# A change to a kernel

A Trainium2 kernel in Tile. Each change is traced through the code before it is run; then its result is given, and at the end why.

## The inputs

From the reference program:

~~~python
D_MODEL = 2048
BATCH = 1
SEQ = 512
DEPTH = 1
CHUNK = 64
MEM_TOKENS = 256
NORM_EPS = 1e-6
GDN_HEAD_DIM = 128
GDN_WIDTH = D_MODEL // 2
GDN_HEADS = GDN_WIDTH // GDN_HEAD_DIM
GDN_CONV = 4
GDN_COLS = 4 * GDN_WIDTH + 2 * GDN_HEADS
RWKV_HEAD_DIM = 64
RWKV_WIDTH = D_MODEL - GDN_WIDTH
RWKV_HEADS = RWKV_WIDTH // RWKV_HEAD_DIM
RWKV_DECAY_RANK = 64
RWKV_AAA_RANK = 64
RWKV_GATE_RANK = 160
RWKV_GN_EPS = 64e-5
RWKV_COLS = 3 * RWKV_WIDTH + RWKV_DECAY_RANK + RWKV_AAA_RANK + RWKV_GATE_RANK
IN_PROJ_COLS = GDN_COLS + RWKV_COLS
XA_HEADS = 4
XA_HEAD_DIM = D_MODEL // XA_HEADS
D_FF = 4 * D_MODEL
kernel_name = "hybrid_gdn_rwkv7_xattn_block"
~~~

The reference program's inputs, by name, type and shape:

~~~text
x: float32 [1, 512, 2048]
mem: float32 [1, 256, 2048]
norm_mix: float32 [1, 2048]
w_in: float32 [1, 2048, 7472]
gdn_conv_w: float32 [1, 4, 3072]
gdn_A_log: float32 [1, 8]
gdn_dt_bias: float32 [1, 8]
gdn_norm_w: float32 [1, 128]
rwkv_mu: float32 [1, 3360]
rwkv_w0: float32 [1, 1024]
rwkv_w2: float32 [1, 64, 1024]
rwkv_a0: float32 [1, 1024]
rwkv_a2: float32 [1, 64, 1024]
rwkv_g2: float32 [1, 160, 1024]
rwkv_k_k: float32 [1, 1024]
rwkv_k_a: float32 [1, 1024]
rwkv_r_k: float32 [1, 16, 64]
rwkv_ln_w: float32 [1, 1024]
rwkv_ln_b: float32 [1, 1024]
w_out: float32 [1, 2048, 2048]
norm_xattn: float32 [1, 2048]
norm_mem: float32 [1, 2048]
xattn_wq: float32 [1, 2048, 2048]
xattn_wk: float32 [1, 2048, 2048]
xattn_wv: float32 [1, 2048, 2048]
xattn_wo: float32 [1, 2048, 2048]
norm_mlp: float32 [1, 2048]
mlp_w_up: float32 [1, 2048, 8192]
mlp_w_down: float32 [1, 8192, 2048]
norm_final: float32 [2048]
~~~

## The kernel

This version passes the check below. Parts that the changes do not touch are left out, as marked.

~~~python
import math
from contextlib import ExitStack
import numpy as np
import concourse.bass as bass
import concourse.tile as tile
from concourse import mybir
F32 = mybir.dt.float32
F32R = mybir.dt.float32r
AF = mybir.ActivationFunctionType
ALU = mybir.AluOpType
AX = mybir.AxisListType
PSUM = bass.MemoryType.PSUM
DRAM = bass.MemoryType.DRAM
P = 128
T = 512
M = 256
KD = 16
GH = 8
NIN = 59
C = math.exp(-0.5)
CST = {}
_off = 0
for _n, _w in (("ident", 128), ("ones", 128), ("bones", 128), ("mA", 128),
               ("lv64", 2 * 64), ("lv128", 3 * 128), ("sneg", 128), ("mbias", 128),
# ... lines 25 to 30 left out
for _n, _w in (("norm_mix", 16), ("norm_xattn", 16), ("norm_mem", 16), ("norm_mlp", 16),
# ... lines 32 to 37 left out
def constants():
# ... lines 39 to 43 left out
    put("ident", np.eye(P))
    put("ones", 1.0)
# ... lines 46 to 54 left out
    put("lv64", np.concatenate([np.tile(level(64, 16 << l), (2, 1)) for l in range(2)], 1))
    put("lv128", np.concatenate([level(128, 16 << l) for l in range(3)], 1))
# ... lines 57 to 60 left out
def build(tc, I, out):
    nc = tc.nc
    V, S, GP, PE = nc.vector, nc.scalar, nc.gpsimd, nc.tensor
    es = ExitStack()
    pc = es.enter_context(tc.tile_pool(name="pc", bufs=1))
    pd = es.enter_context(tc.tile_pool(name="pd", bufs=1, space=DRAM))
    ps = es.enter_context(tc.tile_pool(name="ps", bufs=1, space=PSUM))
    pw = es.enter_context(tc.tile_pool(name="pw", bufs=1))
    pa = es.enter_context(tc.tile_pool(name="pa", bufs=1))
    pq_cm = tc.tile_pool(name="pq", bufs=1)
    pq = pq_cm.__enter__()
    prm = pc.tile([P, NPRM], F32, name="prm")
    nc.sync.dma_start(prm, I["prm"])
    NC0 = 256
    cst0 = pc.tile([P, NC0], F32, name="cst0")
    nc.sync.dma_start(cst0, I["cst"][:, 0:NC0])
    cst = pq.tile([P, NCST - NC0], F32, name="cst")
    nc.sync.dma_start(cst, I["cst"][:, NC0:])
    def K(name):
        o, w = CST[name]
        return cst0[:, o:o + w] if o < NC0 else cst[:, o - NC0:o - NC0 + w]
    def col(name, i=0):
        o, w = PRM[name]
        return prm[:, o + i:o + i + 1]
    def cols(name):
        o, w = PRM[name]
        return prm[:, o:o + w]
    ident, ones, bones = K("ident"), K("ones"), K("bones")
    def cbias(v, nm):
        t = pc.tile([P, 1], F32, name=f"cb_{nm}")
        V.memset(t, float(v))
        return t
    b_eps6 = cbias(1e-6, "e6")
# ... lines 94 to 101 stand in the diff
        S.activation(o, x, AF.Ln, bias=eps, scale=scale)
        if bias is None:
            S.activation(o, o, AF.Exp, scale=-0.5)
        else:
            S.activation(o, o, AF.Exp, scale=-0.5, bias=bias)
    def split(src, hi, lo, gain=None):
        if gain is None:
            S.copy(hi, src)
            V.tensor_tensor(out=lo, in0=src, in1=hi.bitcast(F32), op=ALU.subtract)
        else:
            S.activation(hi, src, AF.Copy, scale=gain)
            V.scalar_tensor_tensor(out=lo, in0=src, scalar=gain, in1=hi.bitcast(F32),
                                   op0=ALU.mult, op1=ALU.subtract)
    NWR, NWS, NY = 3, 2, 6
    wcnt = [0]
    def wload(src):
        wcnt[0] += 1
        raw = pw.tile([P, 1024], F32, tag="wraw", name=f"wraw{wcnt[0]}", bufs=NWR)
        nc.sync.dma_start(raw if len(src.shape) == 2 else raw.rearrange("p (a b) -> p a b", b=P), src)
        hi = pw.tile([P, 1024], F32R, tag="whi", name=f"whi{wcnt[0]}", bufs=NWS)
# ... lines 122 to 136 stand in the diff
    KQd = [pd.tile([P, 1024], F32, name=f"kqd{i}", tag=f"kqd{i}") for i in range(16)]
    VOd = [pd.tile([P, 8, 512], F32, name=f"vod{i}", tag=f"vod{i}") for i in range(4)]
    rstd = pc.tile([P, T], F32, name="rstd")
    pm_cm = tc.tile_pool(name="pm", bufs=1)
    pm = pm_cm.__enter__()
    cnt = [0]
    def tl(tag, w=512, bufs=1, dt=F32, pool=None):
        cnt[0] += 1
        return (pool or pm).tile([P, w], dt, tag=tag, name=f"{tag}_{cnt[0]}", bufs=bufs)
# ... lines 146 to 151 stand in the diff
    for k in range(KD):
        if k == 8:
            pre.append(wload(I["w_in"][0][:, 1024:2048]))
        xr = tl(("gq", "gk", "gv", "gz")[k % 4])
        nc.sync.dma_start(xr, I["xT"][:, k, :])
        hi, lo = act_tile(f"xhi{k}"), act_tile(f"xlo{k}")
        split(xr, hi, lo, col("norm_mix", k))
        xhi.append(hi)
        xlo.append(lo)
        if k == 0:
            S.activation(acc, xr, AF.Square)
        else:
# ... lines 164 to 172 stand in the diff
    hw0, ha0, hka = dp[:, 27:35], dp[:, 35:43], dp[:, 43:51]
    for o, n in ((hw0, "w0"), (ha0, "a0"), (hka, "ka")):
        V.tensor_scalar(out=o, in0=cols(n), scalar1=0.5, scalar2=None, op0=ALU.mult)
    hgnw = dp[:, 148:149]
    V.tensor_scalar(out=hgnw, in0=col("gnw"), scalar1=0.5, scalar2=None, op0=ALU.mult)
    hconv = dp[:, 51:147]
    V.tensor_scalar(out=hconv, in0=cols("conv"), scalar1=0.5, scalar2=None, op0=ALU.mult)
    nA = dp[:, 147:148]
# ... lines 181 to 200 stand in the diff
    shiftmix(0, 0, wa)
    S.activation(wa[0:64, :], wa[0:64, :], AF.Tanh)
    shiftmix(1, 1, sg1)
    S.activation(sg1, sg1, AF.Tanh, scale=0.5)
    V.tensor_scalar(out=sg1, in0=sg1, scalar1=0.5, scalar2=0.5, op0=ALU.mult, op1=ALU.add)
    shiftmix(2, 2, y2)
    S.activation(y2[0:32, :], y2[0:32, :], AF.Tanh, scale=0.5)
    V.tensor_scalar(out=y2[0:32, :], in0=y2[0:32, :], scalar1=0.5, scalar2=0.5,
                    op0=ALU.mult, op1=ALU.add)
    R = tl("gE")
    V.memset(R, 0.0)
    g8 = slice(32, 40)
    b8 = slice(64, 72)
    x_, e_ = short(), short()
    V.tensor_scalar(out=x_[g8, :], in0=y2[g8, :], scalar1=col("dtb")[g8, :], scalar2=None, op0=ALU.add)
    V.scalar_tensor_tensor(out=e_[g8, :], in0=x_[g8, :], scalar=-1.0, in1=x_[g8, :],
                           op0=ALU.mult, op1=ALU.min)
    S.activation(e_[g8, :], e_[g8, :], AF.Exp)
    S.activation(e_[g8, :], e_[g8, :], AF.Ln, bias=b_one[g8, :])
    V.scalar_tensor_tensor(out=x_[g8, :], in0=x_[g8, :], scalar=0.0, in1=e_[g8, :],
                           op0=ALU.max, op1=ALU.add)
    V.tensor_scalar(out=x_[g8, :], in0=x_[g8, :], scalar1=nA[g8, :], scalar2=None, op0=ALU.mult)
    rs128 = tl("E2")
    V.memset(rs128[g8, :], 1.0)
    for c in range(4):
        V.memset(rs128[g8, c * P:c * P + 1], 0.0)
    V.tensor_tensor_scan(out=R[g8, :], data0=rs128[g8, :], data1=x_[g8, :], initial=0.0,
                         op0=ALU.mult, op1=ALU.add)
    R3 = R.rearrange("p (c t) -> p c t", t=P)
    tail = tl("kp")
    t3 = tail.rearrange("p (c t) -> p c t", t=P)
    V.tensor_tensor(out=t3[g8], in0=R3[g8, :, P - 1:P].broadcast_to([8, 4, P]),
                    in1=R3[g8], op=ALU.subtract)
    S.activation(R[96:104, :], tail[g8, :], AF.Exp)
    S.activation(R[b8, :], y2[b8, :], AF.Tanh, scale=0.5)
    V.tensor_scalar(out=R[b8, :], in0=R[b8, :], scalar1=0.5, scalar2=0.5, op0=ALU.mult, op1=ALU.add)
# ... lines 237 to 243 stand in the diff
    hA, hB = slice(0, 64), slice(64, 128)
    WTz = pq.tile([P, 8, P], F32, name="WTz")
# ... lines 246 to 267 stand in the diff
    bg = {}
    def views(z, n):
        full = z.rearrange("(g s) -> g s", s=n * n + n)[:, 0:n * n].rearrange("g (r c) -> r g c", c=n)
        blk = z.rearrange("(q u) -> q u", u=16 * n + 16)[:, 0:16 * n].rearrange(
            "q (r c) -> q r c", c=n)[:, :, 0:16]
        return full, blk
    for n in (64, 128):
        for t in ("T", "U"):
            size = NB[n] * (n * n + n)
            z = pd.tile([size], F32, name=f"bg{n}{t}", tag=f"bg{n}{t}")
            zr = z.rearrange("(r c) -> r c", r=130 if n == 64 else 129)
            for r0 in range(0, zr.shape[0], P):
# ... lines 280 to 286 stand in the diff
        nd = pd.tile([NB[n] * (n * n + n)], F32, name=f"nd{nm}", tag=f"nd{nm}")
        full, blk = views(nd, n)
        store(full)
        s1, s2 = short(512, sh), short(512, sh)
        q = lambda a: a[0:np_].rearrange("p (a b) -> p a b", b=16)
        D, Td, Ud = q(s1[:, 0:256]), q(s1[:, 256:512]), q(s2[:, 0:256])
        nc.scalar.dma_start(D, blk)
        GP.memset(s1[0:np_, 256:512], 0.0)
        GP.memset(s1[0:np_, 256:512:17], 1.0)
        for j in range(15):
            m = 15 - j
            t = s2[0:np_, 256:256 + m * (j + 1)].rearrange("p (a b) -> p a b", b=j + 1)
            GP.tensor_tensor(out=t, in0=D[:, j, j + 1:16].unsqueeze(2).broadcast_to([np_, m, j + 1]),
# ... lines 300 to 306 stand in the diff
            full, blk = views(z, n)
            nc.scalar.dma_start(blk, b)
            if half:
                nc.scalar.dma_start(v(dst)[hA], full[:, 0:8, :])
# ... lines 311 to 316 stand in the diff
            mk = masks[:, l * n:(l + 1) * n].unsqueeze(1).broadcast_to([P, nb, n])
            X = tl(tags[0])
            px = psb(f"{nm}x{l}", mx)
# ... lines 320 to 325 stand in the diff
                p1 = psb(f"{nm}t{l}", mx)
                for c in range(nb):
                    for r in rows:
                        mm(v(p1)[r, c, :], v(Tt)[r, c, :], v(X)[r, c, :])
# ... lines 330 to 351 stand in the diff
        tw = short()
        S.activation(tw, pW, AF.Tanh, scale=0.5, bias=hw0[:, j:j + 1])
        V.tensor_scalar(out=tw, in0=tw, scalar1=-0.5 * C, scalar2=-0.5 * C, op0=ALU.mult, op1=ALU.add)
        Lg = short()
        V.tensor_tensor_scan(out=Lg, data0=K("rst64"), data1=tw, initial=0.0, op0=ALU.mult, op1=ALU.add)
        E1 = pm.tile([P, 8, 65], F32, tag="E1", name=f"E1_{j}", bufs=1)
        V.memset(E1[:, :, 0:1], 1.0)
        S.activation(E1[:, :, 1:65], c3(Lg), AF.Exp)
        E2 = tl("E2")
# ... lines 361 to 376 stand in the diff
        kE = short()
        V.scalar_tensor_tensor(out=kE, in0=kk, scalar=0.5, in1=E2, op0=ALU.mult, op1=ALU.mult)
        AR = pm.tile([P, 8, 2, 64], F32, tag="AR", name=f"AR{j}", bufs=1)
        V.tensor_tensor(out=AR[:, :, 1, :], in0=c3(r_), in1=E1[:, :, 1:65], op=ALU.mult)
        V.scalar_tensor_tensor(out=AR[:, :, 0, :], in0=c3(kk), scalar=-1.0, in1=E1[:, :, 0:64],
                               op0=ALU.mult, op1=ALU.mult)
        for h, a, b in ((hA, 0, 1), (hB, 1, 0)):
            V.scalar_tensor_tensor(out=BK[h, :, a, :], in0=c3(tA)[h], scalar=1.0, in1=c3(kE)[h],
                                   op0=ALU.add, op1=ALU.mult)
            V.tensor_tensor(out=BK[h, :, b, :], in0=c3(kp)[h], in1=c3(E2)[h], op=ALU.mult)
        rk = short()
# ... lines 388 to 393 stand in the diff
        V.tensor_tensor(out=bon, in0=pb, in1=v_, op=ALU.mult)
        flat = lambda a: a.rearrange("p a b -> p (a b)")
        G = []
        for h, nm in ((hA, "A"), (hB, "B")):
            g = pm.tile([P, 8, P], F32, tag=f"G{nm}", name=f"G{nm}{j}", bufs=1)
            for q in range(2):
                pg = psb(f"pg{nm}{j}_{q}")
                for c in range(4):
                    mm(pg[:, c * P:(c + 1) * P], flat(BK[h, q * 4 + c]), flat(AR[h, q * 4 + c]))
                V.tensor_tensor(out=g[:, q * 4:q * 4 + 4, :], in0=pg.rearrange("p (c t) -> p c t", t=P),
                                in1=K("mA").unsqueeze(1).broadcast_to([P, 4, P]), op=ALU.mult)
            G.append(g)
        GA, GB = G
# ... lines 407 to 422 stand in the diff
        for c in range(8):
            for a, b in cross:
                mm(pv[b, CS[c]], v_[a, CS[c]], ident[a, a])
        UV = pm.tile([P, 2, 512], F32, tag="BK", name=f"UV{j}", bufs=1)
        U, VV = UV[:, 0], UV[:, 1]
        S.copy(VV, pv)
        for c in range(8):
            for a, b in heads:
# ... lines 431 to 436 stand in the diff
                mm(pak[b, CS[c]], (GA if a == hB else GB)[a, c, 0:64], VV[a, CS[c]])
        AkV = tl("tA")
        S.copy(AkV, pak)
        for c in range(7):
            for a, b in cross:
                mm(pkv[b, CS[c]], Kt[a, CS[c]], VV[a, CS[c]])
        Qs = tl("Qs")
        V.tensor_tensor(out=c3(Qs)[:, 1:8], in0=c3(pkv)[:, 0:7],
                        in1=lam[:, 0:7].unsqueeze(2).broadcast_to([P, 7, 64]), op=ALU.mult)
        pov = psb(f"pov{j}")
        for c in range(8):
            for a, b in cross:
# ... lines 449 to 455 stand in the diff
                mm(pu[b, CS[c]], Tt[a, c, :], AkV[a, CS[c]])
        V.tensor_copy(U, pu)
        for c in range(1, 8):
            for a, b in heads:
# ... lines 460 to 470 stand in the diff
            if c > 0:
                V.scalar_tensor_tensor(out=Qs[:, nx], in0=Qs[:, CS[c]], scalar=lm, in1=Qs[:, nx],
# ... lines 473 to 481 stand in the diff
                mm(po[b, CS[c]], U[a, CS[c]], (GA if b == hA else GB)[a, c, 64:128], start=c == 7, stop=False)
        for c in range(1, 8):
            for a, b in heads:
# ... lines 485 to 502 stand in the diff
        V.tensor_tensor(out=cen, in0=pg, in1=cen, op=ALU.mult)
        nc.scalar.dma_start(mixd[8 + j], cen)
# ... lines 505 to 512 stand in the diff
            S.activation(a, y[:, 0:512], AF.Copy, scale=cv(0))
            for i in range(1, 4):
                V.scalar_tensor_tensor(out=a, in0=y[:, i:i + 512], scalar=cv(i), in1=a,
                                       op0=ALU.mult, op1=ALU.add)
            t = gsh()
            S.activation(t, a, AF.Tanh)
            o = tl(("gq", "gk", "gv")[s])
# ... lines 520 to 525 stand in the diff
        zs = tl("gz")
        V.scalar_tensor_tensor(out=zs, in0=zt, scalar=1.0, in1=z, op0=ALU.add, op1=ALU.mult)
        c3 = lambda a: a.rearrange("p (c t) -> p c t", t=P)
        nrm = []
# ... lines 530 to 535 stand in the diff
            rsq(rn, pn, 1.0, b_eps6, bias)
            xn = tl(("gkn", "gqn")[len(nrm)])
# ... lines 538 to 546 stand in the diff
        V.tensor_copy(eg.unsqueeze(2), c3(EG)[:, :, P - 1:P])
        for c in range(4):
            cs = slice(c * P, (c + 1) * P)
            V.scalar_tensor_tensor(out=E[:, cs], in0=E[:, cs], scalar=RT[:, c, 0, h:h + 1],
                                   in1=K("mbias"), op0=ALU.subtract, op1=ALU.min)
        S.activation(E, E, AF.Exp)
        Es = tl("gEs")
        GP.tensor_tensor(out=c3(Es), in0=c3(E), in1=K("sneg").unsqueeze(1).broadcast_to([P, 4, P]), op=ALU.mult)
        kb = tl("gk")
        V.tensor_tensor(out=kb, in0=kn, in1=B, op=ALU.mult)
# ... lines 557 to 562 stand in the diff
            mm(pkk[:, cs], kn[:, cs], kb[:, cs])
        for c in range(4):
            cs = slice(c * P, (c + 1) * P)
            mm(pqk[:, cs], kn[:, cs], qn[:, cs])
# ... lines 567 to 585 stand in the diff
            r1 = vb[:, cs]
            if c > 0:
                p1 = psb(f"gs1_{h}_{c}", "scg", 1)
# ... lines 589 to 597 stand in the diff
            mm(p3[:, 0:P], kt[:, cs], vns[:, cs])
            nx = slice((c + 1) * P, (c + 2) * P)
            if c == 0:
                S.copy(Ss[:, nx], p3[:, 0:P])
# ... lines 602 to 607 stand in the diff
            mm(po[:, cs], vns[:, cs], Aq[:, cs], start=True, stop=c == 0)
            if c > 0:
                mm(po[:, cs], Ss[:, cs], qd[:, cs], start=False, stop=True)
        o = gsh()
# ... lines 612 to 617 stand in the diff
        rsq(rs, pn, 1.0 / 128, b_eps6)
        V.tensor_tensor(out=o, in0=o, in1=rs, op=ALU.mult)
# ... lines 620 to 630 stand in the diff
    def btile(nm):
        return pl.tile([P, 512], F32R, tag="actb", name=nm, bufs=32)
    def sl2(w=512):
# ... lines 634 to 670 stand in the diff
            wh, wl = wload(I["wqT"][n][:, g * 1024:(g + 1) * 1024])
            pt = psb(f"kq{n}_{g}", "mm", 2)
            for hh in range(2):
                o = pt[:, hh * M:(hh + 1) * M]
                for d in range(4):
                    k = g * 8 + hh * 4 + d
                    sl = slice((hh * 4 + d) * P, (hh * 4 + d + 1) * P)
                    mm(o, wh[:, sl], khi[k], start=(d == 0), stop=False)
                    mm(o, wh[:, sl], klo[k], start=False, stop=False)
                    mm(o, wl[:, sl], khi[k], start=False, stop=(d == 3))
            ev = sl2()
            S.copy(ev, pt)
            nc.scalar.dma_start(KQd[n][:, g * 512:(g + 1) * 512], ev)
        r = sl2()
        nc.sync.dma_start(r, mixd[n])
        hi, lo = btile(f"oh{n}"), btile(f"ol{n}")
# ... lines 687 to 693 stand in the diff
            for q in range(2):
                wh, wl = wload(I["wo"][g, h][:, q * 1024:(q + 1) * 1024])
                for mt in range(2):
                    for e in range(2):
                        d = q * 2 + e
                        sl = slice(e * 512, e * 512 + 512)
                        vh = vhi[h * 4 + d][:, mt * P:(mt + 1) * P]
                        vl = vlo[h * 4 + d][:, mt * P:(mt + 1) * P]
                        mm(pts[mt], vh, wh[:, sl], start=(d == 0), stop=False)
                        mm(pts[mt], vh, wl[:, sl], start=False, stop=False)
                        mm(pts[mt], vl, wh[:, sl], start=False, stop=(d == 3))
            for mt in range(2):
                ev = sl2()
                S.copy(ev, pts[mt])
                nc.scalar.dma_start(VOd[g][:, h * 2 + mt, :], ev)
    def finish(n, acc):
        if n == 0:
            S.activation(acc, hres[n], AF.Square)
        else:
            sq = sl2()
            S.activation(sq, hres[n], AF.Square)
            V.tensor_tensor(out=acc, in0=acc, in1=sq, op=ALU.add)
    acc = pl.tile([P, T], F32, tag="acc", name="acc1", bufs=1)
    hh_, hl_ = [], []
    for n in range(KD):
        xr = sl2()
        nc.sync.dma_start(xr, I["xT"][:, n, :])
        pt = psb(f"op{n}", "mm", 2)
        gemm(pt, I["w_out"][n], KD, oh, ol)
        V.tensor_tensor(out=hres[n], in0=pt, in1=xr, op=ALU.add)
        hi, lo = act_tile(f"hh{n}"), act_tile(f"hl{n}")
        split(hres[n], hi, lo, col("norm_xattn", n))
        hh_.append(hi)
        hl_.append(lo)
        finish(n, acc)
    pcol = psb("pcol")
    for t in range(4):
        mm(pcol[:, t:t + 1], acc[:, t * P:(t + 1) * P], ones[:, 0:1])
    rcol = pc.tile([P, 4], F32, name="rcol")
    rsq(rcol, pcol[:, 0:4], 1.0 / 2048, b_eps6)
    V.tensor_scalar(out=rcol, in0=rcol, scalar1=512.0 ** -0.5, scalar2=None, op0=ALU.mult)
    nrcol = pc.tile([P, 4], F32, name="nrcol")
    V.tensor_scalar(out=nrcol, in0=rcol, scalar1=-1.0, scalar2=None, op0=ALU.mult)
    phi = [btile(f"phi{m}") for m in range(8)]
    plo = [btile(f"plo{m}") for m in range(8)]
    for g in range(2):
        pts = [psb(f"sc{g}_{t}", ("mm", "mm", "mg", "mg")[t]) for t in range(4)]
        for n2 in range(8):
            cnt[0] += 1
            raw = pw.tile([P, 1024], F32, tag="wraw", name=f"kqr{cnt[0]}", bufs=NWR)
            for i in range(2):
                nc.sync.dma_start(raw[:, i * 512:(i + 1) * 512], KQd[2 * n2 + i][:, g * 512:(g + 1) * 512])
            wh = pw.tile([P, 1024], F32R, tag="whi", name=f"kqh{cnt[0]}", bufs=NWS)
            wl = pw.tile([P, 1024], F32R, tag="wlo", name=f"kql{cnt[0]}", bufs=NWS)
            split(raw, wh, wl)
            for i in range(2):
                n = 2 * n2 + i
# ... lines 751 to 756 left out
        ptr = [[None] * 2 for _ in range(2)]
        probs = []
        for t in range(4):
            for e in range(2):
                s = pts[t][:, e * M:(e + 1) * M]
                mx = pl.tile([P, 1], F32, tag="mx1", name=f"mx{g}_{t}_{e}", bufs=4)
                V.tensor_reduce(out=mx, in_=s, axis=AX.X, op=ALU.max)
                nb = pl.tile([P, 1], F32, tag="nb1", name=f"nb{g}_{t}_{e}", bufs=4)
                V.tensor_tensor(out=nb, in0=mx, in1=nrcol[:, t:t + 1], op=ALU.mult)
                pr = pl.tile([P, 512], F32, tag="actb", name=f"pr{g}_{t}_{e}", bufs=32)[:, 0:M]
                sm = pl.tile([P, 1], F32, tag="sm1", name=f"sm{g}_{t}_{e}", bufs=4)
                S.activation(pr, s, AF.Exp, bias=nb, scale=rcol[:, t:t + 1], accum_out=sm)
                V.reciprocal(out=sm, in_=sm)
                V.tensor_scalar(out=pr, in0=pr, scalar1=sm, scalar2=None, op0=ALU.mult)
                probs.append(pr)
        for e in range(2):
            for mt in range(2):
                pt = psb(f"ptr{g}_{e}_{mt}")
                for t in range(4):
                    PE.transpose(pt[:, t * P:(t + 1) * P], probs[t * 2 + e][:, mt * P:(mt + 1) * P], ident)
                kk = (g * 2 + e) * 2 + mt
                S.copy(phi[kk], pt)
                V.tensor_tensor(out=plo[kk], in0=pt, in1=phi[kk].bitcast(F32), op=ALU.subtract)
    acc = pl.tile([P, T], F32, tag="acc", name="acc2", bufs=1)
    nh_, nl_ = [], []
    for n in range(KD):
        pt = psb(f"at{n}", "mm", 2)
        gemm(pt, VOd[n // 4][:, :, (n % 4) * P:(n % 4 + 1) * P], 8, phi, plo)
        V.tensor_tensor(out=hres[n], in0=hres[n], in1=pt, op=ALU.add)
        hi, lo = act_tile(f"nh{n}"), act_tile(f"nl{n}")
        split(hres[n], hi, lo, col("norm_mlp", n))
        nh_.append(hi)
        nl_.append(lo)
        finish(n, acc)
    pt = psb("pss2")
    mm(pt, ones, acc)
    rsq(rstd, pt, 1.0 / 2048, b_eps6)
    for e in range(8):
        uh, ul = [], []
        for i in range(8):
            pt = psb(f"up{e}_{i}", "mm", 2)
            gemm(pt, I["w_up"][e * 8 + i], KD, nh_, nl_)
            r = sl2()
            S.activation(r, pt, AF.Relu)
            V.tensor_tensor(out=r, in0=r, in1=rstd, op=ALU.mult)
            V.tensor_tensor(out=r, in0=r, in1=r, op=ALU.mult)
            hi, lo = btile(f"uh{e}_{i}"), btile(f"ul{e}_{i}")
            split(r, hi, lo)
            uh.append(hi)
            ul.append(lo)
        for n in range(KD):
            pt = psb(f"dn{e}_{n}", "mm", 2)
            gemm(pt, I["w_dn"][e, n], 8, uh, ul)
            V.tensor_tensor(out=hres[n], in0=hres[n], in1=pt, op=ALU.add)
    acc = pl.tile([P, T], F32, tag="acc", name="acc3", bufs=1)
    for n in range(KD):
        finish(n, acc)
    pt = psb("pss3")
    mm(pt, ones, acc)
    rsq(rstd, pt, 1.0 / 2048, b_eps6)
    for n in range(KD):
        o = sl2()
        V.scalar_tensor_tensor(out=o, in0=hres[n], scalar=col("norm_final", n), in1=rstd,
# ... lines 820 to 822 left out
def layout(inputs):
# ... lines 824 to 828 left out
    d["xT"] = np.ascontiguousarray(a["x"][0].T.reshape(16, P, T).transpose(1, 0, 2))
    d["memT"] = np.ascontiguousarray(a["mem"][0].T.reshape(16, P, M).transpose(1, 0, 2))
# ... lines 831 to 834 left out
    w = a["w_in"][0]
# ... lines 836 to 841 left out
    for j in range(8):
        s = slice(j * P, (j + 1) * P)
        blocks += [w[:, r0:][:, s], w[:, r0 + GW:][:, s], w[:, r0 + 2 * GW:][:, s]]
        blocks += [w[:, i * GW:][:, s] for i in range(4)]
    d["w_in"] = tiles(np.concatenate(blocks, 1))
    prm = np.zeros((P, NPRM), f)
    def put(name, arr, rows=slice(0, P)):
        o, n = PRM[name]
        prm[rows, o:o + n] = arr
    cols = lambda v: v.reshape(-1, P).T
    for n in ("norm_mix", "norm_xattn", "norm_mem", "norm_mlp"):
# ... lines 853 to 862 left out
    put("mu", mt.T)
# ... lines 864 to 870 left out
    put("dtb", a["gdn_dt_bias"][0].reshape(8, 1), slice(32, 40))
    put("alog", a["gdn_A_log"][0].reshape(8, 1), slice(32, 40))
# ... lines 873 to 879 left out
    d["wk"] = tiles(a["xattn_wk"][0])
    d["wv"] = tiles(a["xattn_wv"][0])
    d["wqT"] = tiles(np.ascontiguousarray(a["xattn_wq"][0].T))
# ... lines 883 to 890 left out
def kernel(**inputs):
    import concourse.bacc as bacc
    from concourse.bass_utils import run_bass_kernel_spmd
    arrays = layout(inputs)
    nc = bacc.Bacc("TRN2", target_bir_lowering=False, num_devices=1)
    aps = {n: nc.dram_tensor(f"in_{n}", v.shape, mybir.dt.from_np(v.dtype), kind="ExternalInput").ap()
           for n, v in arrays.items()}
    out = nc.dram_tensor("out_0_dram", (16, P, T), F32, kind="ExternalOutput").ap()
# ... lines 899 to 902 left out
    return np.ascontiguousarray(y.reshape(2048, T).T).reshape(1, T, 2048)
~~~

## The check

Each version is built for the chip and then run in the instruction-level simulator with its race detector on. The run must end, and the outputs must be finite and agree with the reference within bounds. A version can fail by a data race, a semaphore race, a deadlock, NaN or inf, wrong values, a read of memory that it has not written, or a refusal by the build. The simulator fills memory that was never written with NaN and refuses most reads of bytes that still belong to an earlier tile. Tile gives a tile its slot at its first write; tiles of one tag take their slots in the order in which the code first writes them, while other ready work may be reordered; a deadlock over slots is found when the kernel is built. The race detector takes semaphore waits and drains, with what follows from them, as order. Queue order serves between TensorE's matmuls and transposes, except in the row-tile case below; on another engine it does not order a compute instruction's write after an earlier compute instruction's read, whatever the distance. It also counts as data races, when nothing orders them, two engines on one PSUM bank and 32-partition quadrant, reads included; two matmuls from different row tiles of one tiling mode into one bank and quadrant; and two Pool instructions in which different Q7 cores both read or both write the same 16 partitions, the cores being counted from each operand's start partition. A wait on an engine's compute instruction covers its earlier compute instructions. Most reads of SBUF or PSUM bytes last written under another tensor's name are refused, padding included.

## Change 1, to the kernel above

~~~diff
--- before.py
+++ after.py
@@ -94,8 +94,19 @@
     b_gn = cbias(64e-5, "gn")
     b_one = cbias(1.0, "one")
     b_lq = cbias(-0.5 * math.log(128.0), "lq")
+    pet = [0.0]
     def mm(o, l, r, start=True, stop=True):
         PE.matmul(o, l, r, start=start, stop=stop)
+        n, rows = o.free_size(), l.partition_size()
+        if l.dtype == F32R:
+            pet[0] += n * 0.417 + 13.3
+        elif rows < 128 and n < 128:
+            pet[0] += 62
+        else:
+            pet[0] += 2 * max(n * 0.833 + 6, 105)
+    def tr(o, i, idn):
+        PE.transpose(o, i, idn)
+        pet[0] += 110 if i.partition_size() > 64 else 62
     def psb(nm, tag="mx", bufs=2):
         return ps.tile([P, 512], F32, tag=tag, name=nm, bufs=bufs)
     def rsq(o, x, scale, eps, bias=None):
@@ -122,15 +133,21 @@
         lo = pw.tile([P, 1024], F32R, tag="wlo", name=f"wlo{wcnt[0]}", bufs=NWS)
         split(raw, hi, lo)
         return hi, lo
-    def gemm(pt, wsrc, nk, hi, lo, pre=()):
+    def gemm(*a, **k):
+        for _ in gemm_steps(*a, **k):
+            pass
+    def gemm_steps(pt, wsrc, nk, hi, lo, pre=()):
         for h in range(nk // 8):
             wh, wl = pre[h] if h < len(pre) else wload(wsrc[:, h * 1024:(h + 1) * 1024] if nk > 8 else wsrc)
             for kk in range(8):
                 k = h * 8 + kk
                 sl = slice(kk * P, (kk + 1) * P)
                 mm(pt, wh[:, sl], hi[k], start=(k == 0), stop=False)
+                yield
                 mm(pt, wh[:, sl], lo[k], start=False, stop=False)
+                yield
                 mm(pt, wl[:, sl], hi[k], start=False, stop=(k == nk - 1))
+                yield
     def act_tile(nm, dt=F32R):
         return pa.tile([P, 512], dt, tag="act", name=nm, bufs=32)
     mixd = [pd.tile([P, T], F32, name=f"mixd{i}", tag=f"mixd{i}") for i in range(16)]
@@ -146,6 +163,8 @@
     NSH = {"sr": 2, "st": 2, "sg": 3}
     def short(w=512, t="sr"):
         return tl(t, 512, NSH[t])[:, 0:w]
+    manual = tc.manual_schedule(engines={mybir.EngineType.PE})
+    manual.__enter__()
     xhi, xlo = [], []
     acc = tl("r")
     pre = [wload(I["w_in"][0][:, 0:1024])]
@@ -164,9 +183,10 @@
             sq = short()
             S.activation(sq, xr, AF.Square)
             GP.tensor_tensor(out=acc, in0=acc, in1=sq, op=ALU.add)
-    pt = psb("pss")
-    mm(pt, ones, acc)
-    rsq(rstd, pt, 1.0 / 2048, b_eps6)
+    def input_norm():
+        pt = psb("pss")
+        mm(pt, ones, acc)
+        rsq(rstd, pt, 1.0 / 2048, b_eps6)
     dp = pq.tile([P, 149], F32, name="dp")
     omu = dp[:, 0:27]
     V.tensor_scalar(out=omu, in0=cols("mu"), scalar1=-1.0, scalar2=1.0, op0=ALU.mult, op1=ALU.add)
@@ -181,20 +201,28 @@
     S.activation(nA, col("alog"), AF.Exp)
     V.tensor_scalar(out=nA, in0=nA, scalar1=-1.0, scalar2=None, op0=ALU.mult)
     ys = {}
+    ytime = {}
     def inproj(n):
         pt = psb(f"py{n}", "mm", 2)
-        gemm(pt, I["w_in"][n], KD, xhi, xlo, pre if n == 0 else ())
+        yield from gemm_steps(pt, I["w_in"][n], KD, xhi, xlo, pre if n == 0 else ())
         y = tl("y", 515, NY)
         GP.memset(y[:, 0:3], 0.0)
         V.tensor_tensor(out=y[:, 3:515], in0=pt, in1=rstd, op=ALU.mult)
         ys[n] = y
+        ytime[n] = pet[0] + 1500
     def shiftmix(n, mi, o):
         y = ys.pop(n)
         S.activation(o, y[:, 2:514], AF.Copy, scale=col("mu", mi))
         V.scalar_tensor_tensor(out=o, in0=y[:, 3:515], scalar=omu[:, mi:mi + 1],
                                in1=o, op0=ALU.mult, op1=ALU.add)
-    for n in range(3):
-        inproj(n)
+    first = [inproj(n) for n in range(3)]
+    for g, k in ((first[0], 48), (first[1], 20)):
+        for _ in range(k):
+            next(g)
+    input_norm()
+    for g in first:
+        for _ in g:
+            pass
     wa = pq.tile([P, T], F32, name="wa")
     sg1 = pq.tile([P, T], F32, name="sg1")
     y2 = pq.tile([P, T], F32, name="y2")
@@ -237,7 +265,7 @@
     RT = pq.tile([P, 4, 3, 8], F32, name="RT")
     pt = psb("prt")
     for c in range(4):
-        PE.transpose(pt[:, c * P:(c + 1) * P], R[:, c * P:(c + 1) * P], ident)
+        tr(pt[:, c * P:(c + 1) * P], R[:, c * P:(c + 1) * P], ident)
     V.tensor_copy(RT, pt.rearrange("p (c a b) -> p c a b", a=4, b=32)[:, :, 1:4, 0:8])
     Rd = pd.tile([64, T], F32, name="Rd", tag="Rd")
     nc.scalar.dma_start(Rd, R[32:96, :])
@@ -246,22 +274,6 @@
     BTz = pq.tile([P, 8, P], F32, name="BTz")
     GP.memset(WTz, 0.0)
     GP.memset(BTz, 0.0)
-    macc = tl("k")
-    for k in range(KD):
-        mr = short(256)
-        nc.sync.dma_start(mr, I["memT"][:, k, :])
-        if k == 0:
-            S.activation(macc[:, 0:M], mr, AF.Square)
-        else:
-            sq = short(256)
-            S.activation(sq, mr, AF.Square)
-            V.tensor_tensor(out=macc[:, 0:M], in0=macc[:, 0:M], in1=sq, op=ALU.add)
-    pt = psb("pms")
-    mm(pt[:, 0:M], ones, macc[:, 0:M])
-    mrs0 = short(256)
-    rsq(mrs0, pt[:, 0:M], 1.0 / 2048, b_eps6)
-    mrsd = pd.tile([P, M], F32, name="mrsd", tag="mrsd")
-    nc.scalar.dma_start(mrsd, mrs0)
     NB = {64: 16, 128: 4}
     zb = tl("v")
     V.memset(zb, 0.0)
@@ -280,7 +292,7 @@
                 m = min(P, zr.shape[0] - r0)
                 nc.scalar.dma_start(zr[r0:r0 + m], zb[0:m, 0:zr.shape[1]])
             bg[n, t] = z
-    def inverse(nm, store, NT, n, masks, tags, sh, mx):
+    def inverse_blocks(nm, store, n, tags, sh):
         nb = 512 // n
         np_ = NB[n] * n // 16
         half = n == 64
@@ -300,7 +312,6 @@
                              in1=Td[:, j:j + 1, 0:j + 1].broadcast_to([np_, m, j + 1]), op=ALU.mult)
             GP.tensor_tensor(out=Td[:, j + 1:16, 0:j + 1], in0=Td[:, j + 1:16, 0:j + 1], in1=t, op=ALU.add)
         GP.tensor_copy(Ud, Td.rearrange("p a b -> p b a"))
-        yield
         v = lambda a: a.rearrange("p (c t) -> p c t", t=n)
         Tm, Tt = tl(tags[1]), tl(tags[2])
         for z, b, dst in ((bg[n, "T"], Td, Tm), (bg[n, "U"], Ud, Tt)):
@@ -311,6 +322,11 @@
                 nc.scalar.dma_start(v(dst)[hB], full[:, 8:16, :])
             else:
                 nc.scalar.dma_start(v(dst), full)
+        return Tm, Tt
+    def inverse_levels(nm, Tm, Tt, NT, n, masks, tags, mx):
+        nb = 512 // n
+        half = n == 64
+        v = lambda a: a.rearrange("p (c t) -> p c t", t=n)
         rows = (hA, hB) if half else (slice(0, 128),)
         nlev = n.bit_length() - 5
         for l in range(nlev):
@@ -320,6 +336,7 @@
             for c in range(nb):
                 for r in rows:
                     mm(v(px)[r, c, :], NT(c, r), v(Tm)[r, c, :])
+            yield 1500
             V.tensor_tensor(out=v(X), in0=v(px), in1=mk, op=ALU.mult)
             p2 = psb(f"{nm}u{l}", mx)
             if l < nlev - 1:
@@ -330,22 +347,20 @@
             for c in range(nb):
                 for r in rows:
                     mm(v(p2)[r, c, :], v(X)[r, c, :], v(Tt)[r, c, :])
+            yield 2000 if l < nlev - 1 else 1300
             if l < nlev - 1:
                 V.tensor_tensor(out=Tm, in0=Tm, in1=p1, op=ALU.add)
             V.tensor_tensor(out=Tt, in0=Tt, in1=p2, op=ALU.add)
-        yield v(Tt)
+        return v(Tt)
     def rwkv(j):
-        r_, k_, v_ = tl("r"), tl("k"), tl("v")
         base = 3 + 7 * j
-        shiftmix(base, 3 + 3 * j, r_)
-        shiftmix(base + 1, 4 + 3 * j, k_)
-        shiftmix(base + 2, 5 + 3 * j, v_)
         js = slice(j * P, (j + 1) * P)
         lw, lg = tl("lw", P), tl("lg", 2 * P)
         nc.scalar.dma_start(lw, I["w2a2"][:, js])
         nc.scalar.dma_start(lg[:, 0:P], I["g2a"][:, js])
         nc.scalar.dma_start(lg[0:32, P:2 * P], I["g2b"][:, js])
         c3 = lambda a: a.rearrange("p (c t) -> p c t", t=64)
+        yield 4000
         pW, pA = psb(f"pW{j}"), psb(f"pA{j}")
         mm(pW, lw[0:64, :], wa[0:64, :])
         mm(pA, lw[64:128, :], wa[64:128, :])
@@ -361,16 +376,28 @@
         S.activation(E2, Lg, AF.Exp, scale=-1.0)
         tA = tl("tA")
         S.activation(tA, pA, AF.Tanh, scale=0.5, bias=ha0[:, j:j + 1])
+        yield "y", base + 1
+        k_ = tl("k")
+        shiftmix(base + 1, 4 + 3 * j, k_)
         kp = tl("kp")
         V.tensor_scalar(out=kp, in0=tA, scalar1=-1.0, scalar2=hka[:, j:j + 1], op0=ALU.add, op1=ALU.mult)
         V.scalar_tensor_tensor(out=kp, in0=kp, scalar=1.0, in1=k_, op0=ALU.add, op1=ALU.mult)
         sq = short()
         S.activation(sq, k_, AF.Square, scale=col("kk", j))
+        yield 5000
         pn = psb(f"pn{j}")
         mm(pn, bones, sq)
+        tn = pet[0]
         rsq(sq, pn, 1.0, b_eps6)
         kk = short()
         V.scalar_tensor_tensor(out=kk, in0=k_, scalar=col("kk", j), in1=sq, op0=ALU.mult, op1=ALU.mult)
+        yield "y", base
+        r_ = tl("r")
+        shiftmix(base, 3 + 3 * j, r_)
+        yield "y", base + 2
+        v_ = tl("v")
+        shiftmix(base + 2, 5 + 3 * j, v_)
+        yield "ev", ("po", j - 1)
         lam = tl("lam", 8, 2)
         V.tensor_copy(lam.unsqueeze(2), E1[:, :, 64:65])
         BK = pm.tile([P, 8, 2, 64], F32, tag="BK", name=f"BK{j}", bufs=1)
@@ -388,6 +415,7 @@
         V.tensor_tensor(out=rk, in0=r_, in1=kp, op=ALU.mult)
         BR = short(P)
         V.tensor_scalar(out=BR, in0=bones, scalar1=col("rk", j), scalar2=None, op0=ALU.mult)
+        yield max(tn + 13000 - pet[0], 9000)
         pb = psb(f"pb{j}")
         mm(pb, BR, rk)
         bon = tl("bon")
@@ -407,16 +435,15 @@
         def store(full):
             nc.scalar.dma_start(full[:, 0:8, :], GA[hA, :, 0:64])
             nc.scalar.dma_start(full[:, 8:16, :], GB[hB, :, 0:64])
-        inv = inverse(f"ri{j}", store, lambda c, r: (GA if r == hA else GB)[r, c, 0:64], 64, K("lv64"),
-                      ("k", "r", "E2"), "sr", "mx")
-        next(inv)
+        Tm, Tt = inverse_blocks(f"ri{j}", store, 64, ("k", "r", "E2"), "sr")
+        tinv = pet[0] + 28000
         CS = [slice(c * 64, (c + 1) * 64) for c in range(8)]
         heads = ((hA, hA), (hB, hB))
         cross = ((hB, hA), (hA, hB))
         Kt = tl("Kt")
         for h, x, y, pk in ((hA, 0, hB, psb(f"pk0_{j}")), (hB, 64, hA, psb(f"pk1_{j}"))):
             for c in range(8):
-                PE.transpose(pk[:, CS[c]], flat(BK[h, c]), ident[h, h])
+                tr(pk[:, CS[c]], flat(BK[h, c]), ident[h, h])
             S.copy(BTz[h, :, x:x + 64], c3(pk)[h])
             S.copy(Kt[y], pk[y])
         pv, pat = psb(f"pv{j}"), psb(f"pat{j}")
@@ -431,6 +458,7 @@
                 mm(pat[b, CS[c]], AR[a, c, 0, :], ident[a, a])
         At = tl("At")
         S.copy(At, pat)
+        yield 2500
         pak, pkv = psb(f"pak{j}"), psb(f"pkv{j}")
         for c in range(8):
             for a, b in cross:
@@ -449,7 +477,9 @@
                 mm(pov[b, CS[c]], VV[a, CS[c]], (GA if b == hA else GB)[a, c, 64:128])
         ov = tl("Kt")
         S.copy(ov, pov)
-        Tt = next(inv)
+        yield tinv - pet[0]
+        Tt = yield from inverse_levels(f"ri{j}", Tm, Tt, lambda c, r: (GA if r == hA else GB)[r, c, 0:64],
+                                       64, K("lv64"), ("k", "r", "E2"), "mx")
         pu, pwt = psb(f"pu{j}"), psb(f"pwt{j}")
         for c in range(8):
             for a, b in heads:
@@ -460,11 +490,14 @@
                 mm(pwt[b, CS[c]], At[a, CS[c]], Tt[a, c, :])
         for h, x in ((hA, 0), (hB, 64)):
             S.copy(WTz[h, 1:8, x:x + 64], c3(pwt)[h, 1:8])
+        events.add(("W", j))
+        yield 1500
         for c in range(7):
             if c > 0:
                 p1 = psb(f"rs1_{j}_{c}", "scr", 1)
                 mm(p1[:, 0:64], WTz[:, c, :], Qs[:, CS[c]])
                 V.tensor_tensor(out=U[:, CS[c]], in0=p1[:, 0:64], in1=U[:, CS[c]], op=ALU.add)
+                yield 900
             p3 = psb(f"rs3_{j}_{c}", "scr", 1)
             mm(p3[:, 0:64], BTz[:, c, :], U[:, CS[c]])
             lm, nx = lam[:, c:c + 1], CS[c + 1]
@@ -473,9 +506,11 @@
                                        op0=ALU.mult, op1=ALU.add)
             V.scalar_tensor_tensor(out=Qs[:, nx], in0=p3[:, 0:64], scalar=lm, in1=Qs[:, nx],
                                    op0=ALU.mult, op1=ALU.add)
+            yield 950
         p1 = psb(f"rs1_{j}_7", "scr", 1)
         mm(p1[:, 0:64], WTz[:, 7, :], Qs[:, CS[7]])
         V.tensor_tensor(out=U[:, CS[7]], in0=p1[:, 0:64], in1=U[:, CS[7]], op=ALU.add)
+        yield 900
         po = psb(f"po{j}", "scr", 1)
         for c in range(7, -1, -1):
             for a, b in heads:
@@ -485,18 +520,22 @@
                 mm(po[b, CS[c]], Qs[a, CS[c]], AR[a, c, 1, :], start=False, stop=c == 7)
         o = short(t="st")
         V.tensor_tensor(out=o, in0=po, in1=ov, op=ALU.add)
+        events.add(("po", j))
+        yield 1300
         pmn = psb(f"pmn{j}", "scr", 1)
         mm(pmn, bones, o)
         cen = short(t="st")
         V.scalar_tensor_tensor(out=cen, in0=pmn, scalar=-1.0 / 64, in1=o, op0=ALU.mult, op1=ALU.add)
         sq = short(t="st")
         S.activation(sq, cen, AF.Square)
+        yield 2800
         pvr = psb(f"pvr{j}", "scr", 1)
         mm(pvr, bones, sq)
         rsq(sq, pvr, 1.0 / 64, b_gn)
         V.tensor_tensor(out=cen, in0=cen, in1=sq, op=ALU.mult)
         S.activation(cen, cen, AF.Identity, scale=col("lnw", j), bias=col("lnb", j))
         V.tensor_tensor(out=cen, in0=cen, in1=bon, op=ALU.add)
+        yield 3500
         pg = psb(f"pgt{j}", "scr", 1)
         mm(pg, lg[:, 0:P], sg1, start=True, stop=False)
         mm(pg, lg[0:32, P:2 * P], y2[0:32, :], start=False, stop=True)
@@ -505,8 +544,12 @@
     def gdn(h):
         base = 3 + 7 * h + 3
         gsh = lambda w=512: short(w, "sg")
+        E, B = tl("gE"), tl("gqd")
+        nc.scalar.dma_start(E, Rd[h:h + 1, :].broadcast_to([P, T]))
+        nc.scalar.dma_start(B, Rd[32 + h:33 + h, :].broadcast_to([P, T]))
         silu = []
         for s in range(3):
+            yield "y", base + s
             y = ys.pop(base + s)
             a = gsh()
             cv = lambda i: hconv[:, (s * 8 + h) * 4 + i:(s * 8 + h) * 4 + i + 1]
@@ -520,6 +563,7 @@
             V.scalar_tensor_tensor(out=o, in0=t, scalar=1.0, in1=a, op0=ALU.add, op1=ALU.mult)
             silu.append(o)
         q_, k_, v_ = silu
+        yield "y", base + 3
         z = ys.pop(base + 3)[:, 3:515]
         zt = gsh()
         S.activation(zt, z, AF.Tanh, scale=0.5)
@@ -530,6 +574,7 @@
         for x, bias in ((k_, None), (q_, b_lq)):
             sq = gsh()
             S.activation(sq, x, AF.Square)
+            yield 5000 if x is k_ else 1500
             pn = psb(f"gn{h}_{len(nrm)}", "mg")
             mm(pn, ones, sq)
             rn = gsh()
@@ -538,9 +583,6 @@
             V.tensor_tensor(out=xn, in0=x, in1=rn, op=ALU.mult)
             nrm.append(xn)
         kn, qn = nrm
-        E, B = tl("gE"), tl("gqd")
-        nc.scalar.dma_start(E, Rd[h:h + 1, :].broadcast_to([P, T]))
-        nc.scalar.dma_start(B, Rd[32 + h:33 + h, :].broadcast_to([P, T]))
         EG = tl("gEG")
         S.activation(EG, E, AF.Exp)
         eg = tl("eg", 4, 2)
@@ -557,6 +599,7 @@
         wd, qd = tl("gq"), B
         V.tensor_tensor(out=wd, in0=kb, in1=EG, op=ALU.mult)
         V.tensor_tensor(out=qd, in0=qn, in1=EG, op=ALU.mult)
+        yield 7000
         pkk, pqk = psb(f"pkk{h}", "mg"), psb(f"pqk{h}", "mg")
         for c in range(4):
             cs = slice(c * P, (c + 1) * P)
@@ -567,19 +610,22 @@
         NTm, Aq = tl("gEG"), tl("gAq")
         V.tensor_tensor(out=NTm, in0=pkk, in1=Es, op=ALU.mult)
         V.tensor_tensor(out=Aq, in0=pqk, in1=E, op=ALU.mult)
+        Tm, Tt = inverse_blocks(f"gi{h}", lambda full: nc.scalar.dma_start(full, c3(NTm)), P,
+                                ("gkn", "gk", "gqn"), "sg")
+        tinv = pet[0] + 28000
         pvt, pkt = psb(f"pvt{h}", "mg"), psb(f"pkt{h}", "mg")
         for c in range(4):
             cs = slice(c * P, (c + 1) * P)
-            PE.transpose(pvt[:, cs], v_[:, cs], ident)
+            tr(pvt[:, cs], v_[:, cs], ident)
         for c in range(4):
             cs = slice(c * P, (c + 1) * P)
-            PE.transpose(pkt[:, cs], kn[:, cs], ident)
+            tr(pkt[:, cs], kn[:, cs], ident)
         vb, kt = tl("gv"), tl("gkt")
         V.tensor_tensor(out=c3(vb), in0=c3(pvt), in1=RT[:, :, 1, h:h + 1].broadcast_to([P, 4, P]), op=ALU.mult)
         V.tensor_tensor(out=c3(kt), in0=c3(pkt), in1=RT[:, :, 2, h:h + 1].broadcast_to([P, 4, P]), op=ALU.mult)
-        *_, Tt = inverse(f"gi{h}", lambda full: nc.scalar.dma_start(full, c3(NTm)),
-                     lambda c, r: NTm[:, c * P:(c + 1) * P], P, K("lv128"),
-                     ("gkn", "gk", "gqn"), "sg", "mg")
+        yield tinv - pet[0]
+        Tt = yield from inverse_levels(f"gi{h}", Tm, Tt, lambda c, r: NTm[:, c * P:(c + 1) * P], P,
+                                       K("lv128"), ("gkn", "gk", "gqn"), "mg")
         vns, Ss = tl("gE"), tl("gEs")
         for c in range(4):
             cs = slice(c * P, (c + 1) * P)
@@ -589,9 +635,11 @@
                 mm(p1[:, 0:P], wd[:, cs], Ss[:, cs])
                 r1 = short(P, "sg")
                 V.tensor_tensor(out=r1, in0=vb[:, cs], in1=p1[:, 0:P], op=ALU.subtract)
+                yield 900
             p2 = psb(f"gs2_{h}_{c}", "scg", 1)
             mm(p2[:, 0:P], Tt[:, c, :], r1)
             S.copy(vns[:, cs], p2[:, 0:P])
+            yield 900
             if c == 3:
                 break
             p3 = psb(f"gs3_{h}_{c}", "scg", 1)
@@ -602,6 +650,7 @@
             else:
                 V.scalar_tensor_tensor(out=Ss[:, nx], in0=Ss[:, cs], scalar=eg[:, c:c + 1], in1=p3[:, 0:P],
                                        op0=ALU.mult, op1=ALU.add)
+            yield 900
         po = psb(f"gpo{h}", "scg", 1)
         for c in range(4):
             cs = slice(c * P, (c + 1) * P)
@@ -612,6 +661,7 @@
         S.copy(o, po)
         sq = gsh()
         S.activation(sq, o, AF.Square)
+        yield 2500
         pn = psb(f"gon{h}", "scg", 1)
         mm(pn, ones, sq)
         rs = gsh()
@@ -620,11 +670,100 @@
         ot = gsh()
         V.scalar_tensor_tensor(out=ot, in0=o, scalar=hgnw, in1=zs, op0=ALU.mult, op1=ALU.mult)
         nc.scalar.dma_start(mixd[h], ot)
-    for j in range(8):
-        for i in range(7):
-            inproj(3 + 7 * j + i)
-        rwkv(j)
-        gdn(j)
+    mhi, mlo = [], []
+    mrs = rstd[:, 0:M]
+    def memory():
+        macc = act_tile("macc", F32)
+        for k4 in range(KD // 4):
+            raw = pw.tile([P, 1024], F32, tag="wraw", name=f"memr{k4}", bufs=NWR)
+            nc.sync.dma_start(raw.rearrange("p (a b) -> p a b", b=M), I["memT"][:, k4 * 4:k4 * 4 + 4, :])
+            for i in range(4):
+                if i % 2 == 0:
+                    hi, lo = act_tile(f"mhi{k4}_{i}"), act_tile(f"mlo{k4}_{i}")
+                    half = raw[:, i * M:(i + 2) * M]
+                    if k4 + i == 0:
+                        S.activation(macc, half, AF.Square)
+                    else:
+                        sq = act_tile(f"msq{k4}_{i}", F32)
+                        S.activation(sq, half, AF.Square)
+                        V.tensor_tensor(out=macc, in0=macc, in1=sq, op=ALU.add)
+                c = slice((i % 2) * M, (i % 2) * M + M)
+                split(raw[:, i * M:(i + 1) * M], hi[:, c], lo[:, c], col("norm_mem", 4 * k4 + i))
+                mhi.append(hi[:, c])
+                mlo.append(lo[:, c])
+        yield
+        pt = psb("pms", "mm", 2)
+        mm(pt[:, 0:M], ones, macc[:, 0:M], start=True, stop=False)
+        mm(pt[:, 0:M], ones, macc[:, M:2 * M], start=False, stop=True)
+        rsq(mrs, pt[:, 0:M], 1.0 / 2048, b_eps6)
+    def memproj(nm, w, hs, ls):
+        for n2 in range(8):
+            hi, lo = act_tile(f"{nm}hi{n2}"), act_tile(f"{nm}lo{n2}")
+            for i in range(2):
+                n = 2 * n2 + i
+                pt = psb(f"{nm}p{n}", "mm", 2)[:, 0:M]
+                yield from gemm_steps(pt, w[n], KD, mhi, mlo)
+                h2, l2 = hi[:, i * M:(i + 1) * M], lo[:, i * M:(i + 1) * M]
+                t = rstd[:, M:2 * M]
+                V.tensor_tensor(out=t, in0=pt, in1=mrs, op=ALU.mult)
+                split(t, h2, l2)
+                hs.append(h2)
+                ls.append(l2)
+    khi, klo = [], []
+    events = {("po", -1), ("po", -2)}
+    def filler():
+        for n in range(3, NIN):
+            while len(ys) >= NY:
+                yield "full"
+            yield from inproj(n)
+        yield from memory()
+        yield from memproj("k", I["wk"], khi, klo)
+    fill = filler()
+    chains = []
+    def start(gen, done):
+        chains.append([gen, ("t", pet[0]), done])
+    def ready(c):
+        k, x = c[1]
+        if k == "t":
+            return x
+        if k == "y":
+            return ytime.get(x, math.inf)
+        return pet[0] if x in events else math.inf
+    def advance(c):
+        try:
+            r = next(c[0])
+            c[1] = r if isinstance(r, tuple) else ("t", pet[0] + r)
+        except StopIteration:
+            chains.remove(c)
+            events.add(c[2])
+    nr, ng = 1, 1
+    start(rwkv(0), ("r", 0))
+    start(gdn(0), ("g", 0))
+    filling = True
+    while chains or nr < 8 or ng < 8:
+        if nr < 8 and ("W", nr - 1) in events:
+            start(rwkv(nr), ("r", nr))
+            nr += 1
+        if ng < 8 and ("g", ng - 1) in events:
+            start(gdn(ng), ("g", ng))
+            ng += 1
+        due = [c for c in chains if ready(c) <= pet[0]]
+        if due:
+            advance(due[0])
+            continue
+        if filling:
+            try:
+                if next(fill) != "full":
+                    continue
+            except StopIteration:
+                filling = False
+        c = min(chains, key=ready)
+        assert ready(c) < math.inf
+        pet[0] = max(pet[0], ready(c))
+        advance(c)
+    for _ in fill:
+        pass
+    manual.__exit__(None, None, None)
     pm_cm.__exit__(None, None, None)
     pq_cm.__exit__(None, None, None)
     pl = es.enter_context(tc.tile_pool(name="pl", bufs=1, reuse_waits="tile"))
@@ -634,37 +773,6 @@
         cnt[0] += 1
         return pl.tile([P, 512], F32, tag="sl", name=f"sl{cnt[0]}", bufs=4)[:, 0:w]
     hres = [pl.tile([P, T], F32, tag=f"h{k}", name=f"h{k}", bufs=1) for k in range(16)]
-    mrs = act_tile("mrs", F32)[:, 0:M]
-    nc.sync.dma_start(mrs, mrsd)
-    mhi, mlo = [], []
-    for k4 in range(KD // 4):
-        raw = pw.tile([P, 1024], F32, tag="wraw", name=f"memr{k4}", bufs=NWR)
-        r3 = raw.rearrange("p (a b) -> p a b", b=M)
-        nc.sync.dma_start(r3, I["memT"][:, k4 * 4:k4 * 4 + 4, :])
-        for i in range(4):
-            k = 4 * k4 + i
-            V.scalar_tensor_tensor(out=r3[:, i, :], in0=r3[:, i, :], scalar=col("norm_mem", k), in1=mrs,
-                                   op0=ALU.mult, op1=ALU.mult)
-        for i2 in range(2):
-            hi, lo = act_tile(f"mhi{k4}_{i2}"), act_tile(f"mlo{k4}_{i2}")
-            split(raw[:, i2 * 512:(i2 + 1) * 512], hi, lo)
-            mhi += [hi[:, 0:M], hi[:, M:2 * M]]
-            mlo += [lo[:, 0:M], lo[:, M:2 * M]]
-    def memproj(nm, w):
-        hs, ls = [], []
-        for n2 in range(8):
-            hi, lo = act_tile(f"{nm}hi{n2}"), act_tile(f"{nm}lo{n2}")
-            for i in range(2):
-                n = 2 * n2 + i
-                pt = psb(f"{nm}p{n}", "mm", 2)[:, 0:M]
-                gemm(pt, w[n], KD, mhi, mlo)
-                h2, l2 = hi[:, i * M:(i + 1) * M], lo[:, i * M:(i + 1) * M]
-                S.copy(h2, pt)
-                V.tensor_tensor(out=l2, in0=pt, in1=h2.bitcast(F32), op=ALU.subtract)
-                hs.append(h2)
-                ls.append(l2)
-        return hs, ls
-    khi, klo = memproj("k", I["wk"])
     oh, ol = [], []
     for n in range(KD):
         for g in range(2):
@@ -687,7 +795,9 @@
         split(r, hi, lo)
         oh.append(hi)
         ol.append(lo)
-    vhi, vlo = memproj("v", I["wv"])
+    vhi, vlo = [], []
+    for _ in memproj("v", I["wv"], vhi, vlo):
+        pass
     for g in range(4):
         for h in range(4):
             pts = [psb(f"vo{g}_{h}_{mt}", ("mm", "mg")[h % 2]) for mt in range(2)]
~~~

### Trace

1. Hunks in order.
   - `mm` gains a host-side counter `pet`; new `tr` wraps `PE.transpose`.
   - `gemm` drains the generator `gemm_steps`.
   - `manual_schedule` for the PE opens before `xhi`.
   - The input norm becomes `input_norm`, called after 48 steps of inproj 0 and 20 of inproj 1 (tags mx, mm, whi, wlo).
   - `inproj` becomes a generator with `ytime`; the `prt` transposes use `tr`.
   - The mem norm (tag k, `mrsd`) is removed.
   - `inverse` splits into `inverse_blocks` and `inverse_levels`.
   - `rwkv` gains yields and its r/k/v mixes move. `gdn` gains yields, loads E and B first, and runs its blocks before the v/k transposes.
   - `memory`, `memproj` and `filler` run inside the phase (tags act, wraw, mm; `rstd` halves as scratch); the scheduler loop drives the chains.
   - The old memory code in `pl` goes; `memproj("v")` is drained there.

2. Start-up. `first[0]` is advanced 48 times, and 16 k's × 3 yields = 48, so it stops after its last matmul, before `y` is written. `first[1]` with 20 steps is inside h=0 (24 steps). `input_norm` writes `rstd` before either generator reaches `in1=rstd`. Live PSUM: two mm tiles, bufs 2; inproj 2 takes its tile only after `y(0)` and `y(1)` were written. whi: `pre[0]` and `pre[1]` hold two slots, and inproj 1 takes one after gen 0's uses. The closure's `acc` is still the "r" tile, since the rebinding in the later phase has not run. Closed.

3. Can the host loop stick or trip `assert ready(c) < math.inf`? `filler` refuses an inproj at `len(ys) >= NY` (6). A chain at infinity waits for a y not yet produced, or for ("po", j-1). In the second case rwkv(j-1) is a live chain with finite times after W. If both chains wait for unproduced y's, everything below them was popped, except possibly y(base), because base+1 is asked for first. Then `ys` holds few entries and the filler is not full. First trip: y 3 and 4 are produced, k_ takes 4, r_ takes 3, v_ takes 5, gdn takes 6 to 9. Last: base 52, gdn up to n=58 = NIN-1. Closed. W is added before the scan, so rwkv(nr) always starts eventually, and `chains` is never empty at `min`: a finished chain leaves its event behind.

4. Y slots: is a seventh y live in code order? Each pop is followed by all its reads before the next yield (`shiftmix`; the three conv taps; `z` in `zt` and `zs`). The filler runs only one inproj at a time, so 6 slots suffice.

5. PE order is now fixed, so a cycle would need a tile whose first write precedes, in code, the last use of the slot's holder. Only rwkv(j+1) after `events.add(("W", j))` overlaps rwkv(j).
   - Before its "ev" wait, rwkv(j+1) writes lw, lg, sr, E1, E2, tA, k, kp, r and v.
   - rwkv(j)'s holders: E2 is Tt, k is X, r is Tm, tA is AkV; all were last read by `pu`/`pwt` or earlier, before W. v_ was last read in `pv`/`bon`, kp in `rk`. E1 was last read by AR and `lam`.
   - sr: rwkv(j) after W uses only "st". rwkv(j+1) holds `kk` over the wait, with `sq` done; 2 slots suffice.

6. lg, bufs 1: rwkv(j+1) writes `lg` at its start, while rwkv(j) reads it at its end in `mm(pg, lg[:, 0:P], sg1...)`. Does this close a cycle? The DMA for lg(j+1) cannot get its slot until `pgt{j}` has read the old one. lg(j+1) has one reader, `pgt{j+1}`, at the end of rwkv(j+1). No PE instruction between, such as `pW` of j+1, reads lg(j+1). Other ready work may pass the held DMA, so PE walks on to `pgt{j}`. `pgt{j}` precedes `pgt{j+1}`: rwkv(j+1) must pass "po" j, 9000 counts and 28000 more, while rwkv(j) needs 1300+2800+3500 and stands earlier in `chains`, so `due[0]` prefers it. No cycle; only a late load.

7. After ("po", j): BK held UV(j), last read in `po`; AR, GA, GB, Qs and ov (Kt) were likewise last read by `po` or the `o` add, and the event follows both. lam has 2 slots. BTz and WTz are persistent and are rewritten only after that. bon(j+1) is written at least 9000 counts later, bon(j) is read after about 4100, so code order is also kept there. `st`: o, cen, sq need o free for sq, and both readers of o come earlier. Closed.

8. PSUM tags: mm belongs to the filler, mx to the pre-W rwkv, scr to its tail, mg and scg to the only live gdn. 2+2+2+1+1 = 8 banks. Tiles held over a yield are px and p1/p2 in `inverse_levels`, two at most, with no other chain on that tag. Open accumulation groups interleaved on PE sit in different banks, so one start does not clear another's bits, which the Trainium skill's PSUM page limits to the bank and quadrants written.

9. The split inverse. In `gdn`, `inverse_blocks` now takes Tm = "gk" and Tt = "gqn" before the `pkt` transposes. Does it overwrite `kn`? kn is "gkn", taken only by X in `inverse_levels`, after `tr(pkt...)`. kb ("gk") is last read by pkk and wd, qn by pqk and qd, all earlier. In `rwkv`, Tm "r" and Tt "E2" are taken after AR, rk, BK and kE read the old holders. s1 and s2 occupy both sr slots once rk and BR are read by `pb`. E ("gE") at the head of gdn follows vns of h-1, read by `gpo`; B ("gqd") follows qd; gdn(h) starts only after ("g", h-1). For h=0, R's reads (the transposes and the Rd DMA) are earlier in code. Closed.

10. act, 32 slots. `memory` comes after inproj 58, so xhi and xlo are dead. It takes macc 1, msq 7 and mhi/mlo 16 = 24. khi/klo add 16: 16+16 = 32 once macc and the squares are released, an exact fit. A strict rotation would catch live mhi slots, but the earlier version would have met that too: 1+16+16 tiles, then vhi on live mhi. Slots come from a free pool, so the fit holds. vhi follows the last khi read in the `wqT` loop.

11. Values. macc sums squares of pairs of 256-column blocks, first written at k4=0, i=0; the two accumulating matmuls add its halves, giving all 16 blocks. `mrs = rstd[:, 0:M]` is written after every inproj read in code. The scale moved from before the product to `pt * mrs`; it is per token, a column in both K and V tiles, and commutes with the sum. `t = rstd[:, M:2M]` is written before `split` reads it. rstd is next rewritten at `pss2`, after memproj v. Operands: VectorE reads one PSUM tensor; GpSimd gets none. The removed `mrsd` has no reader left.

12. Weighing. No fault follows from the steps. The riskiest new access is the early `lg` DMA of rwkv(j+1) into a single slot, closed by its sole reader `mm(pg, lg[:, 0:P], sg1, start=True, stop=False)`, which comes after `pgt{j}` on PE. The remaining risk is a slot deadlock in how the manual PE order meets that held write. The forecast is a pass.

Verdict before the run: it passes the check (chance of passing: 80 in 100).

### Result

The version passed the check. It also gave the right result on a Trainium2 chip.

## Why change 1 passed

A near version read memory that it had not written, or went out of bounds:

~~~text
RuntimeError: Attempt to read data for sbuf tensor rstd_122 (id: 13) accessed memory that's uninitialized
~~~

From that version to this one:

~~~diff
--- before.py
+++ after.py
@@ -217,8 +217,11 @@
                                in1=o, op0=ALU.mult, op1=ALU.add)
     first = [inproj(n) for n in range(3)]
-    for i, g in enumerate(first):
-        for k, _ in enumerate(g):
-            if i == 1 and k == 20:
-                input_norm()
+    for g, k in ((first[0], 48), (first[1], 20)):
+        for _ in range(k):
+            next(g)
+    input_norm()
+    for g in first:
+        for _ in g:
+            pass
     wa = pq.tile([P, T], F32, name="wa")
     sg1 = pq.tile([P, T], F32, name="sg1")
~~~

The easiest place to break was the first use of `rstd`. `inproj` is now a generator whose tail runs `V.tensor_tensor(out=y[:, 3:515], in0=pt, in1=rstd, op=ALU.mult)`, and the only write of `rstd` that can come before the first such read is in `input_norm()`. `for g, k in ((first[0], 48), (first[1], 20))` resumes generator 0 exactly 2 × 8 × 3 = 48 times. It therefore stops at the last yield of `gemm_steps`, before that multiply. Generator 1 stops within its 48. Then `input_norm()` is traced, and only afterwards does `for g in first` run the tails.

The near version's `for k, _ in enumerate(g)` exhausted generator 0, tail included, before `i == 1 and k == 20` called `input_norm()`. So y 0 was computed from an `rstd` that nothing had written. The message names `rstd_122` as uninitialized. It names no instruction, but the y 0 multiply is the only read of `rstd` traced before `input_norm()` in that version. The deciding rule, from the text of the check and the message, is that a VectorE multiply's read of an SBUF tile with no earlier write in the traced code is refused. The code gives the order.

For the overlapping chains, the events `("W", j)` and `("po", j - 1)` keep most of the reused single-slot tiles behind their last readers. `bon` is kept in order by the counts of the yields, and `lg` is not kept so: its next load stands in the code before `pgt{j}` reads the old one, and waits for the slot.

The trace in hindsight. The forecast was right. Step 2 decided it: 48 steps stop before `y` is written and `input_norm` precedes both tails.
Step 4 is false in "the three conv taps": `cv(0)` plus `range(1, 4)` makes four.
Steps 6 and 12 are false in "has one reader" and "its sole reader": two matmuls read `lg`, the second through `lg[0:32, P:2 * P]`; both are in `pgt`, so the closure stands.
Step 8 is false in "Tiles held over a yield are px and p1/p2": `gemm_steps` also holds its `mm` tile over yields.
Step 10 leaned on the earlier version and on free-pool slots.
The result settles the doubt about a slot deadlock around `lg`, and the exact fit of 32 `act` tiles.

To carry over. When straight-line code becomes generators and a producer is moved among their steps, count the yields and check that no generator runs its tail, which reads the produced tile, before the producer is traced.
